# A change to a kernel

A Trainium2 kernel in Tile for eight cores. Each change is traced through the code before it is run; then its result is given, and at the end why.

## The reference

~~~python
import jax, jax.numpy as jnp
from jax import lax
import numpy as np
D_MODEL = 1024
BATCH = 1
SEQ = 512
DEPTH = 1
MIX_WIDTH = D_MODEL
CONV_WIDTH = D_MODEL // 2
CONV_GROUPS = 8
CONV_GROUP_DIM = CONV_WIDTH // CONV_GROUPS
CONV_KSIZE = 31
GMLP_WIDTH = MIX_WIDTH - CONV_WIDTH
GMLP_HEADS = 8
GMLP_HEAD_DIM = GMLP_WIDTH // GMLP_HEADS
CHUNK = 128
N_GROUPS = 4
EXPERTS_PER_GROUP = 8
N_EXPERTS = N_GROUPS * EXPERTS_PER_GROUP
TOP_K_INNER = 2
D_EXPERT = D_MODEL // 4
N_MOD = 6
EPS = 1e-6
kernel_name = "hybrid_conv_gmlp_hmoe_block"
def rms_norm(x, g):
    xf = x.astype(jnp.float32)
    y = xf * lax.rsqrt(jnp.mean(xf * xf, axis=-1, keepdims=True) + EPS)
    return (y * g.astype(jnp.float32)).astype(x.dtype)
def layer_norm(x, g, b):
    xf = x.astype(jnp.float32)
    mu = jnp.mean(xf, axis=-1, keepdims=True)
    var = jnp.mean(jnp.square(xf - mu), axis=-1, keepdims=True)
    y = (xf - mu) * lax.rsqrt(var + EPS)
    return (y * g.astype(jnp.float32) + b.astype(jnp.float32)).astype(x.dtype)
def modulate(h, shift, scale):
    return h * (1 + scale[:, None, :]) + shift[:, None, :]
def conv_module(z, w_dw, b_dw, ln_g, ln_b):
    a, g = jnp.split(z, 2, axis=-1)
    y = a * jax.nn.sigmoid(g)
    y = lax.conv_general_dilated(
        y, w_dw[:, None, :].astype(y.dtype), window_strides=(1,),
        padding=((CONV_KSIZE - 1, 0),),
        dimension_numbers=("NWC", "WIO", "NWC"),
        feature_group_count=CONV_WIDTH) + b_dw
    B, S, _ = y.shape
    y = layer_norm(y.reshape(B, S, CONV_GROUPS, CONV_GROUP_DIM), ln_g, ln_b)
    return jax.nn.silu(y.reshape(B, S, CONV_WIDTH))
def chunked_sgu(z, ln_g, ln_b, w_s, b_s):
    u, v = jnp.split(jax.nn.gelu(z), 2, axis=-1)
    B, S, _ = u.shape
    v = v.reshape(B, S // CHUNK, CHUNK, GMLP_HEADS, GMLP_HEAD_DIM)
    v = layer_norm(v, ln_g, ln_b)
    w = w_s * jnp.tril(jnp.ones((CHUNK, CHUNK), dtype=w_s.dtype))
    mixed = jnp.einsum("hts,bcshd->bcthd", w, v) + b_s.T[None, None, :, :, None]
    return u * mixed.reshape(B, S, GMLP_WIDTH)
def hier_moe(h, w_coarse, b_coarse, w_fine, b_fine, w_gate, w_up, w_down):
    B, S, D = h.shape
    t = h.reshape(B * S, D)
    coarse_p = jax.nn.softmax((t @ w_coarse + b_coarse).astype(jnp.float32), axis=-1)
    grp = jnp.argmax(coarse_p, axis=-1)
    p_grp = jnp.max(coarse_p, axis=-1)
    fine_logits = (jnp.einsum("td,gde->tge", t, w_fine) + b_fine).astype(jnp.float32)
    fine_sel = jnp.take_along_axis(fine_logits, grp[:, None, None], axis=1)[:, 0]
    fine_p = jax.nn.softmax(fine_sel, axis=-1)
    top_v, top_i = lax.top_k(fine_p, TOP_K_INNER)
    top_v = top_v / jnp.sum(top_v, axis=-1, keepdims=True)
    inner = jnp.sum(jax.nn.one_hot(top_i, EXPERTS_PER_GROUP, dtype=jnp.float32) * top_v[..., None], axis=1)
    gates = (jax.nn.one_hot(grp, N_GROUPS, dtype=jnp.float32)[:, :, None]
             * (p_grp[:, None, None] * inner[:, None, :])).reshape(B * S, N_EXPERTS).astype(h.dtype)
    y = jnp.zeros_like(t)
    for e in range(N_EXPERTS):
        hid = jax.nn.silu(t @ w_gate[e]) * (t @ w_up[e])
        y = y + gates[:, e:e + 1] * (hid @ w_down[e])
    return y.reshape(B, S, D)
def setup_float32(seed: int = 0) -> dict:
    key = jax.random.key(0)
    ks = jax.random.split(key, 24)
    f32 = jnp.float32
    L, D = DEPTH, D_MODEL
    n = lambda k, shape, s: jax.random.normal(k, shape, f32) * s
    return {
        "x": n(ks[0], (BATCH, SEQ, D), 1.0),
        "c": n(ks[1], (BATCH, D), 1.0),
        "w_ada": n(ks[2], (L, D, N_MOD * D), 0.5 * D ** -0.5),
        "b_ada": n(ks[3], (L, N_MOD * D), 0.01),
        "g_mix": 1.0 + n(ks[4], (L, D), 0.02),
        "w_in": n(ks[5], (L, D, 2 * MIX_WIDTH), D ** -0.5),
        "conv_w": n(ks[6], (L, CONV_KSIZE, CONV_WIDTH), CONV_KSIZE ** -0.5),
        "conv_b": n(ks[7], (L, CONV_WIDTH), 0.01),
        "conv_ln_g": 1.0 + n(ks[8], (L, CONV_GROUPS, CONV_GROUP_DIM), 0.02),
        "conv_ln_b": n(ks[9], (L, CONV_GROUPS, CONV_GROUP_DIM), 0.01),
        "sgu_ln_g": 1.0 + n(ks[10], (L, GMLP_HEADS, GMLP_HEAD_DIM), 0.02),
        "sgu_ln_b": n(ks[11], (L, GMLP_HEADS, GMLP_HEAD_DIM), 0.01),
        "sgu_w": n(ks[12], (L, GMLP_HEADS, CHUNK, CHUNK), CHUNK ** -0.5),
        "sgu_b": 1.0 + n(ks[13], (L, GMLP_HEADS, CHUNK), 0.1),
        "w_out": n(ks[14], (L, MIX_WIDTH, D), MIX_WIDTH ** -0.5),
        "g_ffn": 1.0 + n(ks[15], (L, D), 0.02),
        "w_coarse": n(ks[16], (L, D, N_GROUPS), D ** -0.5),
        "b_coarse": n(ks[17], (L, N_GROUPS), 0.01),
        "w_fine": n(ks[18], (L, N_GROUPS, D, EXPERTS_PER_GROUP), D ** -0.5),
        "b_fine": n(ks[19], (L, N_GROUPS, EXPERTS_PER_GROUP), 0.01),
        "w_gate": n(ks[20], (L, N_EXPERTS, D, D_EXPERT), D ** -0.5),
        "w_up": n(ks[21], (L, N_EXPERTS, D, D_EXPERT), D ** -0.5),
        "w_down": n(ks[22], (L, N_EXPERTS, D_EXPERT, D), D_EXPERT ** -0.5),
        "g_final": 1.0 + n(ks[23], (D,), 0.02),
    }
def reference_float32(x, c, w_ada, b_ada, g_mix, w_in, conv_w, conv_b, conv_ln_g, conv_ln_b,
              sgu_ln_g, sgu_ln_b, sgu_w, sgu_b, w_out, g_ffn, w_coarse, b_coarse,
              w_fine, b_fine, w_gate, w_up, w_down, g_final):
    c_act = jax.nn.silu(c)
    for l in range(DEPTH):
        mod = c_act @ w_ada[l] + b_ada[l]
        sh1, sc1, gt1, sh2, sc2, gt2 = jnp.split(mod, N_MOD, axis=-1)
        h = modulate(rms_norm(x, g_mix[l]), sh1, sc1)
        z = h @ w_in[l]
        z_conv = z[..., :2 * CONV_WIDTH]
        z_sgu = z[..., 2 * CONV_WIDTH:]
        y_conv = conv_module(z_conv, conv_w[l], conv_b[l], conv_ln_g[l], conv_ln_b[l])
        y_sgu = chunked_sgu(z_sgu, sgu_ln_g[l], sgu_ln_b[l], sgu_w[l], sgu_b[l])
        mix = jnp.concatenate([y_conv, y_sgu], axis=-1) @ w_out[l]
        x = x + gt1[:, None, :] * mix
        h = modulate(rms_norm(x, g_ffn[l]), sh2, sc2)
        x = x + gt2[:, None, :] * hier_moe(h, w_coarse[l], b_coarse[l], w_fine[l], b_fine[l],
                                           w_gate[l], w_up[l], w_down[l])
    return rms_norm(x, g_final)
_drawn_inputs = setup_float32
def setup_float32(seed=0):
    import zlib
    import numpy as np
    out = dict(_drawn_inputs(seed))
    spreads = {}
    factors = {'b_ada': 4.465,
     'g_mix': 7.957,
     'conv_b': 8.0,
     'conv_ln_g': 8.0,
     'conv_ln_b': 64.0,
     'sgu_ln_g': 8.0,
     'sgu_ln_b': 8.0,
     'sgu_b': 3.194,
     'g_ffn': 5.961,
     'b_coarse': 8.0,
     'b_fine': 8.0,
     'g_final': 8.541}
    for name, (base, spread) in spreads.items():
        noise = np.random.default_rng([zlib.crc32(name.encode()), seed]).standard_normal(out[name].shape)
        drawn = base * np.exp(spread * noise) if base else spread * noise
        out[name] = __import__('jax').numpy.asarray(drawn.astype(out[name].dtype))
    for name, factor in factors.items():
        out[name] = (out[name] * factor).astype(out[name].dtype)
    return out
def setup_inputs():
    return {k: jnp.asarray(v).astype(jnp.bfloat16) for k, v in setup_float32(0).items()}
def reference(**inputs):
    out = reference_float32(**{k: v.astype(jnp.float32) for k, v in inputs.items()})
    return jax.tree.map(lambda v: v.astype(jnp.bfloat16), out)
~~~

## The kernel

This version passes the check below. Parts that the changes do not touch are left out, as marked.

~~~python
from concourse import mybir
import concourse.bass as bass
from concourse.replica_groups import get_cc_xor_peer_info
F32 = mybir.dt.float32
BF = mybir.dt.bfloat16
F16 = mybir.dt.float16
ALU = mybir.AluOpType
ACT = mybir.ActivationFunctionType
AX = mybir.AxisListType
GROUPS = [list(range(8))]
ALL8 = ("core_a", "core_b", "hbm")
EPS = 1e-6
W = 96
WIN = (0, 32, 128, 160)
CAP = 64
FULL = 128
WIDE = 1.3359375
def input_shard_spec():
    return {
        "c": (None, ALL8),
        "w_ada": (None, ALL8, None),
        "conv_w": (None, None, ALL8),
        "conv_b": (None, ALL8),
        "conv_ln_g": (None, ALL8, None),
        "conv_ln_b": (None, ALL8, None),
        "sgu_ln_g": (None, ALL8, None),
        "sgu_ln_b": (None, ALL8, None),
        "sgu_w": (None, ALL8, None, None),
        "sgu_b": (None, ALL8, None),
    }
def kernel(tc, ins, outs):
    nc = tc.nc
    with tc.sbuf_pool(name="sb", bufs=1) as P, tc.psum_pool(name="ps", bufs=8) as PP:
        with tc.manual_schedule(engines={mybir.EngineType.PE, mybir.EngineType.Activation, mybir.EngineType.DVE, mybir.EngineType.SP}):
            body(tc, nc, P, PP, ins, outs)
def body(tc, nc, P, PP, ins, outs):
    V, A, T, G, SP = nc.vector, nc.scalar, nc.tensor, nc.gpsimd, nc.sync
    def ps(shape, dt=F32):
        return PP.tile(shape, dt, name="ps", tag="p")
    def exchange(dst, src, stream, **pattern):
        with tc.collective(replica_groups=GROUPS, shared_outs=[dst], sems=1, stream=stream) as cc:
            (r,) = cc.sems
            inc = cc.remote_dma_broadcast_einops(dst, src, remote_sem=r, **pattern)
            cc.wait_inc(r, inc, acquire=[dst])
    def after(later, first):
        tc.add_manual_dep(later.ins, first.ins.name, mybir.DependencyInfo(mybir.DependencyClass.Sync, mybir.DependencyReason.DATA), reason="order")
    c_sb = P.tile([128, 1], BF, name="c_sb")
    SP.dma_start(out=c_sb[:], in_=ins["c"][0].unsqueeze(1))
    ada = P.tile([128, 6144], BF, name="ada", tag="t4")
    SP.dma_start(out=ada[:, 0:2048], in_=ins["w_ada"][0, :, 0:2048])
    stA = P.tile([128, 128], BF, name="stA")
    A.dma_start(out=stA[0:48, :], in_=ins["b_ada"][0].rearrange("(a b) -> a b", b=128))
    A.dma_start(out=stA[48:56, :], in_=ins["g_mix"][0].rearrange("(a b) -> a b", b=128))
    x_sb = P.tile([128, 4, 1024], BF, name="x_sb", tag="t1")
# ... lines 55 to 57 left out
    identf = P.tile([128, 128], F32, name="identf")
    V.memset(identf[:], 1.0)
    G.affine_select(out=identf[:], in_=identf[:], pattern=[[1, 128]], compare_op=ALU.is_equal, fill=0.0, base=0, channel_multiplier=-1)
    stB = P.tile([128, 128], BF, name="stB")
    V.memset(stB[:], 0.0)
    stW = P.tile([32, 64], BF, name="stW")
    G.dma_start(out=stW[0:31], in_=ins["conv_w"][0])
    sw = P.tile([128, 128], BF, name="sw")
    G.dma_start(out=sw[:], in_=ins["sgu_w"][0, 0])
    betab = P.tile([128, 64], BF, name="betab")
    G.dma_start(out=betab[:], in_=ins["sgu_ln_b"][0, 0].partition_broadcast(128))
    sb_row = P.tile([1, 128], BF, name="sb_row")
    G.dma_start(out=sb_row[:], in_=ins["sgu_b"][0])
    cb_row = P.tile([1, 64], BF, name="cb_row")
# ... lines 72 to 75 left out
    stC = P.tile([8, 128], BF, name="stC")
    brow = P.tile([1, 36], BF, name="brow")
    gfr = P.tile([64, 1024], BF, name="gfr")
    sg = P.tile([128, 1], F32, name="sg")
# ... lines 80 to 83 left out
    ones = P.tile([128, 128], BF, name="ones")
    V.memset(ones[:], 1.0)
    wz = P.tile([128, 512], BF, name="wz")
    V.memset(wz[:], 0.0)
    def warm(n):
        p = ps([128, 512])
        for i in range(n):
            T.matmul(p[:], lhsT=wz[:, 0:128], rhs=wz[:], start=True, stop=True)
    warm(8)
    mhalf = P.tile([128, 4], F32, name="mhalf")
    V.memset(mhalf[:], -0.5)
    ident = P.tile([128, 128], BF, name="ident")
    V.tensor_copy(out=ident[:], in_=identf[:])
    ca = P.tile([128, 1], F32, name="ca")
    V.tensor_tensor(out=ca[:], in0=sg[:], in1=c_sb[:], op=ALU.mult)
    chl = P.tile([128, 2], BF, name="chl")
    V.tensor_copy(out=chl[:, 0:1], in_=ca[:])
    V.tensor_tensor(out=chl[:, 1:2], in0=ca[:], in1=chl[:, 0:1], op=ALU.subtract)
    stp = ps([128, 56], BF)
    T.transpose(stp[:], stA[0:56, :], ident[0:56, 0:56])
    cols1 = P.tile([128, 56], F32, name="cols1")
    V.tensor_copy(out=cols1[:], in_=stp[:])
    ident16 = P.tile([128, 128], F16, name="ident16")
    V.tensor_copy(out=ident16[:], in_=identf[:])
    ident2 = P.tile([128, 64], F32, name="ident2")
    V.tensor_tensor(out=ident2[:], in0=identf[:, 0:64], in1=identf[:, 64:128], op=ALU.add)
    def partial_mm(lo, n, name):
        p = ps([128, n, 2])
        for m in range(n):
            T.matmul(p[:, m, :], lhsT=ada[:, (lo + m) * 128:(lo + m + 1) * 128], rhs=chl[:], start=True, stop=True)
        return p
    def partial_send(p, n, name, stream):
        mine = P.tile([128, n], F32, name=name + "_mine")
        red = V.tensor_reduce(out=mine[:], in_=p[:], axis=AX.X, op=ALU.add)
        every = P.tile([128, 8, n], F32, name=name + "_every")
        exchange(every[:], mine[:], stream, repeat="R p m -> S p R m")
        return every, red
    def partial_sum(every, lo, n, name):
        mod = P.tile([128, n], F32, name=name)
        V.tensor_reduce(out=mod[:], in_=every[:].rearrange("p r m -> p m r"), axis=AX.X, op=ALU.add)
        V.tensor_tensor(out=mod[:], in0=mod[:], in1=cols1[:, lo:lo + n], op=ALU.add)
        return mod
# ... lines 126 to 129 left out
    wi = P.tile([128, 8, 4, 64], BF, name="wi", tag="u0")
# ... lines 131 to 136 left out
    wrb = P.tile([128, 8, 36], BF, name="wrb")
    wo = P.tile([128, 8, 1024], BF, name="wo", tag="wo")
    wg = P.tile([128, 4, 8, 256], BF, name="wg")
    wu = P.tile([128, 4, 8, 256], BF, name="wu")
    wd = P.tile([128, 4, 2, 1024], BF, name="wd")
# ... lines 142 to 147 left out
        wo_d.append(SP.dma_start(out=wo[64 * h:64 * h + 64], in_=ins["w_out"][0, 512 * h:512 * h + 512].rearrange("(r p) n -> p r n", p=64)))
    for e in range(4):
        ex_d.append(SP.dma_start(out=wg[:, e], in_=ins["w_gate"][0, bass.ds(pid + 8 * e, 1)].rearrange("e (k p) f -> p (e k) f", p=128)))
        ex_d.append(SP.dma_start(out=wu[:, e], in_=ins["w_up"][0, bass.ds(pid + 8 * e, 1)].rearrange("e (k p) f -> p (e k) f", p=128)))
        ex_d.append(SP.dma_start(out=wd[:, e], in_=ins["w_down"][0, bass.ds(pid + 8 * e, 1)].rearrange("e (k p) f -> p (e k) f", p=128)))
    xT = P.tile([128, 8, 512], BF, name="xT", tag="t2")
    ssx = P.tile([128, 4], F32, name="ssx")
    junk = P.tile([128, 2, 1024], BF, name="junk", tag="u1")
    def xsq(a, eng):
        if eng is A:
            A.activation(junk[:, 0, :], x_sb[:, a, :], ACT.Square, scale=1.0 / 32, accum_out=ssx[:, a:a + 1])
        else:
            eng.scalar_tensor_tensor(out=junk[:, 1, :], in0=x_sb[:, a, :], scalar=1.0 / 1024, in1=x_sb[:, a, :], op0=ALU.mult, op1=ALU.mult, accum_out=ssx[:, a:a + 1])
    vx = P.tile([128, 4], F32, name="vx")
    rsx = P.tile([128, 4], F32, name="rsx")
    rsb = P.tile([128, 512], F32, name="rsb")
    def xT_half(h):
        for kk in range(2):
            p = ps([128, 4, 256], BF)
            for j in range(4):
                for a in range(2):
                    T.transpose(p[:, j, a * 128:(a + 1) * 128], x_sb[:, 2 * h + a, (4 * kk + j) * 128:(4 * kk + j + 1) * 128], ident[:])
            if kk:
                A.copy(xT[:, 4 * kk:4 * kk + 4, h * 256:(h + 1) * 256], p[:])
            else:
                V.tensor_copy(out=xT[:, 4 * kk:4 * kk + 4, h * 256:(h + 1) * 256], in_=p[:])
    def x_rs(h):
        c = slice(2 * h, 2 * h + 2)
        V.tensor_scalar(vx[:, c], ssx[:, c], EPS, None, op0=ALU.add)
        return G.tensor_tensor(out=rsx[:, c], in0=vx[:, c], in1=mhalf[:, 0:2], op=ALU.pow)
    def x_rsb(h):
        prb = ps([128, 256])
        for a in range(2):
            T.matmul(prb[:, a * 128:(a + 1) * 128], lhsT=rsx[:, 2 * h + a:2 * h + a + 1].to_broadcast([128, 128]), rhs=identf[:], start=True, stop=True)
        A.copy(rsb[:, 256 * h:256 * h + 256], prb[:])
# ... lines 183 to 192 left out
    s1 = P.tile([128, 8], F32, name="s1")
    V.scalar_tensor_tensor(out=s1[:], in0=mod1[:, 8:16], scalar=1.0, in1=cols1[:, 48:56], op0=ALU.add, op1=ALU.mult)
    sh1 = P.tile([128, 8, 2], BF, name="sh1")
    V.tensor_copy(out=sh1[:, :, 0], in_=mod1[:, 0:8])
    V.tensor_tensor(out=sh1[:, :, 1], in0=mod1[:, 0:8], in1=sh1[:, :, 0], op=ALU.subtract)
    whl = P.tile([128, 8, 2, 256], BF, name="whl", tag="t3")
    wiF = wi[:].rearrange("p k s c -> p k (s c)")
    cz = P.tile([128, 2], F32, name="cz")
    def w_hi(eng, t, k):
        cs = slice(t * 128, (t + 1) * 128)
        if eng is A:
            A.activation(whl[:, k, 0, cs], wiF[:, k, cs], ACT.Copy, scale=s1[:, k:k + 1])
        else:
            V.tensor_scalar(whl[:, k, 0, cs], wiF[:, k, cs], s1[:, k:k + 1], None, op0=ALU.mult)
    def w_lo(eng, t, k):
        cs = slice(t * 128, (t + 1) * 128)
        eng.scalar_tensor_tensor(out=whl[:, k, 1, cs], in0=wiF[:, k, cs], scalar=s1[:, k:k + 1], in1=whl[:, k, 0, cs], op0=ALU.mult, op1=ALU.subtract)
    def w_lo_pool(t):
        cs = slice(t * 128, (t + 1) * 128)
        tmp = P.tile([128, 3, 128], F32, name=f"wtmp{t}")
        G.tensor_tensor(out=tmp[:], in0=wiF[:, 5:8, cs], in1=s1[:, 5:8].unsqueeze(2).to_broadcast([128, 3, 128]), op=ALU.mult)
        G.tensor_tensor(out=whl[:, 5:8, 1, cs], in0=tmp[:], in1=whl[:, 5:8, 0, cs], op=ALU.subtract)
# ... lines 215 to 223 left out
    def zc(t):
        pc = ps([128, 2])
        for k in range(8):
            T.matmul(pc[:], lhsT=wiF[:, k, t * 128:(t + 1) * 128], rhs=sh1[:, k, :], start=(k == 0), stop=(k == 7))
        return pc
    def zmm(t, h, mid=None):
        p = ps([128, 256])
        for k in range(8):
            if k == 2 and mid:
                mid()
            for hl in range(2):
                T.matmul(p[:], lhsT=whl[:, k, hl, t * 128:(t + 1) * 128], rhs=xT[:, k, 256 * h:256 * h + 256], start=(k == 0 and hl == 0), stop=(k == 7 and hl == 1))
        return p
    yc = P.tile([128, 544], F16, name="yc")
    V.memset(yc[:, 0:30], 0.0)
    sgm = P.tile([64, 512], F32, name="sgm")
    gvu = P.tile([128, 512], F32, name="gvu")
    z1 = P.tile([128, 512], F32, name="z1")
    z2 = P.tile([128, 512], F32, name="z2")
    def z1_ev(h, p):
        s = slice(256 * h, 256 * h + 256)
        V.tensor_tensor(out=z1[:, s], in0=p[:], in1=rsb[:, s], op=ALU.mult)
        A.activation(sgm[:, s], z1[64:128, s], ACT.Sigmoid, bias=cz[64:128, 0:1])
    def yc_ev(h):
        s = slice(256 * h, 256 * h + 256)
        V.scalar_tensor_tensor(out=yc[0:64, 30 + 256 * h:286 + 256 * h], in0=z1[0:64, s], scalar=cz[0:64, 0:1], in1=sgm[:, s], op0=ALU.add, op1=ALU.mult)
        V.tensor_copy(out=yc[64:128, 29 + 256 * h:285 + 256 * h], in_=yc[0:64, 30 + 256 * h:286 + 256 * h])
    def z2_ev(h, p):
        s = slice(256 * h, 256 * h + 256)
        V.tensor_tensor(out=z2[:, s], in0=p[:], in1=rsb[:, s], op=ALU.mult)
        A.activation(gvu[:, s], z2[:, s], ACT.Gelu_apprx_tanh, bias=cz[:, 1:2])
# ... lines 255 to 261 left out
    V.tensor_reduce(out=cz[:, 0:1], in_=pc[:], axis=AX.X, op=ALU.add)
    rsx1_i = x_rs(1)
    wt = P.tile([128, 2, 16], F32, name="wt")
    V.memset(wt[:], 0.0)
    V.tensor_copy(out=wt[0:64, 0, :], in_=stw[0:64, 0:31:2])
    V.tensor_copy(out=wt[64:128, 0, 0:15], in_=stw[64:128, 1:31:2])
    V.tensor_copy(out=wt[0:64, 1, 1:16], in_=stw[0:64, 1:31:2])
    V.tensor_copy(out=wt[64:128, 1, :], in_=stw[64:128, 0:31:2])
    dg = P.tile([128, 16, 2, 64], BF, name="dg")
# ... lines 271 to 276 left out
    swm = P.tile([128, 128], BF, name="swm")
# ... lines 278 to 283 left out
    cols2 = P.tile([128, 48], F32, name="cols2")
    V.tensor_copy(out=cols2[:], in_=stq[:, 0:48])
    swT = P.tile([128, 128], BF, name="swT")
    V.tensor_copy(out=swT[:], in_=pw[:])
# ... lines 288 to 299 left out
    b2 = P.tile([128, 128], F32, name="b2")
    V.tensor_copy(out=b2[64:128], in_=pb2[64:128])
    def group_norm(p, out, nm, act=False):
        st = P.tile([128, 2, 6], F32, name="bnst" + nm)
        mv = P.tile([128, 2, 2], F32, name="bnmv" + nm)
# ... lines 305 to 308 left out
        rs = P.tile([128, 2], F32, name="bnrs" + nm)
        ve = P.tile([128, 2], F32, name="bnve" + nm)
        V.tensor_scalar(ve[:], mv[:, :, 1], EPS, None, op0=ALU.add)
        G.tensor_tensor(out=rs[:], in0=ve[:], in1=mhalf[:, 0:2], op=ALU.pow)
        if act:
            nb = P.tile([128, 2], F32, name="bnnb" + nm)
        def apply():
            if act:
                V.scalar_tensor_tensor(out=nb[:], in0=mv[:, :, 0], scalar=-1.0, in1=rs[:], op0=ALU.mult, op1=ALU.mult)
            for a in range(2):
                if act:
                    A.activation(out[:, a, :], p[:, a, :], ACT.Identity, bias=nb[:, a:a + 1], scale=rs[:, a:a + 1])
                else:
                    V.tensor_scalar(out[:, a, :], p[:, a, :], mv[:, a, 0:1], rs[:, a:a + 1], op0=ALU.subtract, op1=ALU.mult)
        return apply
    yT = P.tile([128, 512], F32, name="yT")
    ysend = P.tile([128, 8, 2, 64], BF, name="ysend")
    vh = P.tile([128, 4, 64], F16, name="vh")
    mx = P.tile([128, 4, 128], F32, name="mx")
    ch = P.tile([128, 4, 64], F32, name="ch")
    def v_tr(h):
        pv = ps([128, 2, 64])
        for a in range(2):
            T.transpose(pv[:, a, :], gvu[0:64, (2 * h + a) * 128:(2 * h + a + 1) * 128], identf[0:64, 0:64])
        return pv
    def conv(h):
        pcv = ps([128, 2, 64])
        T.matmul(pcv[:], lhsT=ones[0:1, :], rhs=cb_row[:].unsqueeze(1).to_broadcast([1, 2, 64]), start=True, stop=False)
        for i in range(16):
            c = 256 * h + 2 * i
            T.matmul(pcv[:], lhsT=yc[:, c:c + 256:2], rhs=dg[:, i], start=False, stop=(i == 15))
        return pcv
    def sgu_mm(h):
        pm = ps([128, 2, 128])
        for a in range(2):
            T.matmul(pm[64:128, a, :], lhsT=vh[:, 2 * h + a, :], rhs=swT[:], start=True, stop=True)
        return pm
    def sgu_ev(h, pm):
        s = slice(256 * h, 256 * h + 256)
        V.scalar_tensor_tensor(out=mx[64:128, 2 * h:2 * h + 2], in0=pm[64:128], scalar=cols2[64:128, 31:32],
                               in1=b2[64:128].unsqueeze(1).to_broadcast([64, 2, 128]), op0=ALU.mult, op1=ALU.add)
        mxs = mx[64:128, 2 * h:2 * h + 2].rearrange("p a t -> p (a t)")
        yTv = yT[64:128, s].rearrange("p (s q) -> p s q", s=4)
        hi, lo = ysend[64:128, 4 * h:4 * h + 4, 0, :], ysend[64:128, 4 * h:4 * h + 4, 1, :]
        V.tensor_tensor(out=yT[64:128, s], in0=mxs, in1=gvu[64:128, s], op=ALU.mult)
        V.tensor_tensor(out=hi, in0=mxs.rearrange("p (s q) -> p s q", s=4), in1=gvu[64:128, s].rearrange("p (s q) -> p s q", s=4), op=ALU.mult)
        return lambda E: E.tensor_tensor(out=lo, in0=yTv, in1=hi, op=ALU.subtract)
    def conv_tr(h):
        pct = ps([128, 256])
        for a in range(2):
            T.transpose(pct[0:64, a:256:2], ch[:, 2 * h + a, :], identf[:])
        return pct
    def conv_out(h, pct):
        s = slice(256 * h, 256 * h + 256)
        yTv = yT[0:64, s].rearrange("p (s q) -> p s q", s=4)
        hi, lo = ysend[0:64, 4 * h:4 * h + 4, 0, :], ysend[0:64, 4 * h:4 * h + 4, 1, :]
        A.activation(hi, pct[0:64].rearrange("p (s q) -> p s q", s=4), ACT.Silu, bias=cols2[0:64, 32:33], scale=cols2[0:64, 31:32])
        A.activation(yT[0:64, s], pct[0:64], ACT.Silu, bias=cols2[0:64, 32:33], scale=cols2[0:64, 31:32])
        return lambda E: E.tensor_tensor(out=lo, in0=yTv, in1=hi, op=ALU.subtract)
# ... lines 368 to 370 left out
    V.tensor_reduce(out=cz[:, 1:2], in_=pc[:], axis=AX.X, op=ALU.add)
# ... lines 372 to 374 left out
    wr = P.tile([128, 8, 36], F32, name="wr")
    V.tensor_copy(out=wr[:], in_=wrb[:])
    onesf = P.tile([1, 64], F32, name="onesf")
    V.memset(onesf[:], 1.0)
    browf = P.tile([1, 36], F32, name="browf")
    V.tensor_copy(out=browf[:], in_=brow[:])
# ... lines 381 to 383 left out
    st1 = P.tile([128, 4, 6], F32, name="st1")
    mv1 = P.tile([128, 4, 2], F32, name="mv1")
    for a in range(2):
        V.bn_stats(out=st1[:, a, :], in_=pc1[:, a, :])
    for a in range(2):
        V.bn_stats(out=st1[:, 2 + a, :], in_=pv[0][:, a, :])
    for a in range(4):
        V.bn_aggr(out=mv1[:, a, :], in_=st1[:, a, :])
    ve1 = P.tile([128, 4], F32, name="ve1")
    V.tensor_scalar(ve1[:], mv1[:, :, 1], EPS, None, op0=ALU.add)
    rs1 = P.tile([128, 4], F32, name="rs1")
    G.tensor_tensor(out=rs1[:], in0=ve1[:], in1=mhalf[:, 0:4], op=ALU.pow)
    z2_ev(1, p2b)
    nb1 = P.tile([128, 2], F32, name="nb1")
    V.scalar_tensor_tensor(out=nb1[:], in0=mv1[:, 0:2, 0], scalar=-1.0, in1=rs1[:, 0:2], op0=ALU.mult, op1=ALU.mult)
# ... lines 399 to 402 left out
    pre = P.tile([128, 1], F32, name="pre")
# ... lines 404 to 424 left out
    s2 = P.tile([128, 8], F32, name="s2")
    V.scalar_tensor_tensor(out=s2[:], in0=mod2[:, 16:24], scalar=1.0, in1=cols2[:, 40:48], op0=ALU.add, op1=ALU.mult)
    sh2 = mod2[:, 8:16]
    prc = ps([64, 36])
    for k in range(8):
        T.matmul(prc[:], lhsT=mod2[:, 8 + k:9 + k].to_broadcast([128, 64]), rhs=wr[:, k, :], start=(k == 0), stop=False)
    T.matmul(prc[:], lhsT=onesf[:], rhs=browf[:], start=False, stop=True)
    yr = P.tile([128, 8, 2, 64], BF, name="yr")
    exchange(yr[:], ysend[:], "s1", rearrange="R p S h q -> S p R h q")
    xTo = P.tile([128, 8, 64], F32, name="xTo")
    V.tensor_copy(out=xTo[:], in_=xT[:, :, bass.ds(vpid * 64, 64)])
    x1a = P.tile([128, 8, 64], F32, name="x1a")
    g2b = P.tile([128, 8, 2], BF, name="g2b")
    V.tensor_copy(out=g2b[:, :, 0], in_=mod2[:, 24:32])
    V.tensor_tensor(out=g2b[:, :, 1], in0=mod2[:, 24:32], in1=g2b[:, :, 0], op=ALU.subtract)
    tri = P.tile([128, 128], BF, name="tri")
    G.memset(tri[:], 1.0)
    G.affine_select(out=tri[:], in_=tri[:], pattern=[[1, 128]], compare_op=ALU.is_ge, fill=0.0, base=0, channel_multiplier=-1)
    iota16 = P.tile([128, 256], F16, name="iota16")
    G.iota(iota16[:], pattern=[[1, 256]], base=1, channel_multiplier=0, allow_small_or_imprecise_dtypes=True)
    iotap = P.tile([128, 2], F32, name="iotap")
    G.iota(iotap[:], pattern=[[128, 2]], base=1, channel_multiplier=1, allow_small_or_imprecise_dtypes=True)
    gcst = P.tile([128, 4, 4], F32, name="gcst")
    sgn = P.tile([128, 4, 4], F32, name="sgn")
    rks = P.tile([128, 4, 5], F32, name="rks")
    V.memset(rks[:], -float(CAP))
    rnd = P.tile([128, 1], F32, name="rnd")
    V.memset(rnd[:], 0.0)
    room = P.tile([128, 6], F32, name="room")
    V.memset(room[:, 0:4], WIDE * W + 0.5)
    V.memset(room[:, 4:6], WIDE * 128 + 0.5)
    steps = P.tile([128, 7], F32, name="steps")
    for k in range(7):
        V.memset(steps[:, k:k + 1], WIDE * CAP * (k + 1) + 0.5)
    for g, b in enumerate((0.0, 129.0, 128.0, 257.0)):
        V.memset(gcst[:, :, g:g + 1], b)
        V.memset(sgn[:, :, g:g + 1], -1.0 if g % 2 else 1.0)
    hd = P.tile([128, 4, 2, 128], BF, name="hd")
    V.memset(hd[:], 0.0)
    selq = P.tile([128, 16], F32, name="selq")
    V.tensor_reduce(out=selq[:], in_=identf[:].rearrange("p (r q) -> p q r", q=16), axis=AX.X, op=ALU.add)
    sel = P.tile([128, 4, 64], BF, name="sel")
    V.memset(sel[:], 0.0)
    for i in range(4):
        V.tensor_copy(out=sel[:, i, i:64:4], in_=selq[:])
    x1 = P.tile([128, 8, 64], F32, name="x1")
    at = P.tile([128, 8, 64], F32, name="at")
    ab = P.tile([128, 8, 64], BF, name="ab")
    al = P.tile([128, 4, 64], BF, name="al")
    sq = P.tile([128, 8, 64], BF, name="sq")
    hh = P.tile([128, 2, 4, 512], BF, name="hh")
# ... lines 476 to 512 left out
    def plmm(k):
        T.matmul(pl[:], lhsT=at[:, k, :], rhs=wr[:, k, :], start=False, stop=(k == 7))
    def post(h):
        ha = P.tile([64, 512], BF, name=f"ha{h}")
# ... lines 517 to 531 left out
        def send():
            if h:
                after(A.copy(ha[:], p[:]), gt_i)
            exchange(hh[:, h], ha[:], f"h{h}", repeat="R (q i) d -> S (R q) i d", sizes=dict(i=4))
# ... lines 536 to 540 left out
    rc = P.tile([64, 36], F32, name="rc")
    V.tensor_copy(out=rc[:], in_=prc[:])
    send_h1 = post(1)
    def small(n, name):
        return P.tile([64, n], F32, name=name)
    gt = P.tile([64, 8, 5], F32, name="gt")
    rs2 = small(1, "rs2")
    ve2 = small(1, "ve2")
    V.tensor_scalar(ve2[:], pss[:], EPS, None, op0=ALU.add)
    G.tensor_tensor(out=rs2[:], in0=ve2[:], in1=mhalf[0:64, 0:1], op=ALU.pow)
    L0 = P.tile([64, 36], F32, name="L0")
    V.tensor_copy(out=L0[:], in_=pl[:])
    L = P.tile([64, 36], F32, name="L")
    V.scalar_tensor_tensor(out=L[:], in0=L0[:], scalar=rs2[:], in1=rc[:], op0=ALU.mult, op1=ALU.add)
    V.tensor_copy(out=gt[:, :, 4], in_=rs2[:].to_broadcast([64, 8]))
    Lf = L[:, 4:36].rearrange("p (g e) -> p e g", g=4)
    cm = small(1, "cm")
    V.tensor_reduce(out=cm[:], in_=L[:, 0:4], axis=AX.X, op=ALU.max)
    tops = P.tile([64, 4, 8], F32, name="tops")
    for g in range(2):
        V.max(out=tops[:, g, :], in_=L[:, 4 + 8 * g:12 + 8 * g])
    oh = small(4, "oh")
    oh_i = V.tensor_scalar(oh[:], L[:, 0:4], cm[:], None, op0=ALU.is_equal)
    for g in range(2, 4):
        V.max(out=tops[:, g, :], in_=L[:, 4 + 8 * g:12 + 8 * g])
    fm = P.tile([64, 8, 4], F32, name="fm")
    V.tensor_tensor(out=fm[:], in0=Lf, in1=oh[:].unsqueeze(1).to_broadcast([64, 8, 4]), op=ALU.mult)
    msk = P.tile([64, 8, 4], F32, name="msk")
    V.tensor_tensor(out=msk[:], in0=Lf, in1=tops[:, :, 1].unsqueeze(1).to_broadcast([64, 8, 4]), op=ALU.is_ge)
    fs = small(8, "fs")
    V.tensor_reduce(out=fs[:], in_=fm[:], axis=AX.X, op=ALU.add)
    gt_i = V.tensor_tensor(out=gt[:, :, 0:4], in0=msk[:], in1=oh[:].unsqueeze(1).to_broadcast([64, 8, 4]), op=ALU.mult)
    top = small(8, "top")
    V.max(out=top[:], in_=fs[:])
    gr = P.tile([128, 4, 5], F32, name="gr")
    exchange(gr[:], gt[:], "s3", rearrange="R (q i) S g -> S (R q) i g", sizes=dict(i=4))
    send_h1()
    irs = small(1, "irs")
    V.tensor_tensor(out=irs[:], in0=ve2[:], in1=rs2[:], op=ALU.mult)
    cd = small(4, "cd")
    V.tensor_scalar(cd[:], L[:, 0:4], cm[:], None, op0=ALU.subtract)
    ct = small(4, "ct")
    A.activation(ct[:], cd[:], ACT.Tanh, scale=0.5)
    d21 = small(1, "d21")
    V.tensor_tensor(out=d21[:], in0=top[:, 1:2], in1=top[:, 0:1], op=ALU.subtract)
    t21 = small(1, "t21")
    A.activation(t21[:], d21[:], ACT.Tanh, scale=0.5)
    num = small(4, "num")
    V.tensor_scalar(num[:], ct[:], 1.0, None, op0=ALU.add)
    den = small(4, "den")
    V.tensor_scalar(den[:], ct[:], -1.0, 1.0, op0=ALU.mult, op1=ALU.add)
    V.reciprocal(den[:], den[:])
    sm = small(1, "sm")
    V.scalar_tensor_tensor(out=num[:], in0=num[:], scalar=1.0, in1=den[:], op0=ALU.mult, op1=ALU.mult, accum_out=sm[:])
    for d in ex_d[3:6]:
        after(d, first_wo)
    for d in ex_d[6:8]:
        after(d, gt_i)
    pg = small(1, "pg")
    ph = small(1, "ph")
    w12 = small(2, "w12")
    ia = small(8, "ia")
    ib = small(8, "ib")
    gt2 = P.tile([64, 8, 4], F32, name="gt2")
    mks = P.tile([128, 4, 4], BF, name="mks")
    mk_i = V.tensor_tensor(out=mks[:], in0=gr[:, :, 0:4], in1=sgn[:], op=ALU.mult)
    V.tensor_scalar(ph[:], t21[:], 0.5, 0.5, op0=ALU.mult, op1=ALU.add)
    V.reciprocal(pg[:], sm[:])
    V.tensor_scalar(pg[:], pg[:], irs[:], None, op0=ALU.mult)
    cnt6 = P.tile([128, 4, 6], BF, name="cnt6")
    G.tensor_tensor(out=cnt6[:, :, 0:2], in0=gr[:, :, 0:4:2], in1=gr[:, :, 1:4:2], op=ALU.add)
    G.tensor_scalar(cnt6[:, :, 2:6], gr[:, :, 0:4], WIDE, None, op0=ALU.mult)
    x1h = P.tile([64, 1024], BF, name="x1h")
    x1l = P.tile([64, 1024], BF, name="x1l")
    x1f = P.tile([64, 1024], F32, name="x1f", tag="xg")
# ... lines 616 to 624 left out
    pcn = pc2[:, 16:22]
    T.matmul(pr, lhsT=tri[:], rhs=mks[:], start=True, stop=False)
    for i in range(3):
        T.matmul(pr[:, i + 1:4, :], lhsT=ones[:], rhs=mks[:, i:i + 1, :].to_broadcast([128, 3 - i, 4]), start=False, stop=(i == 2))
    for i in range(4):
        T.matmul(pcn, lhsT=ones[:], rhs=cnt6[:, i, :], start=(i == 0), stop=(i == 3))
    g2row = P.tile([128, 1024], F32, name="g2row", tag="g2")
    for h in range(2):
        p = ps([128, 512])
        for j in range(4):
            for i in range(2):
                T.matmul(p[:, j * 128:(j + 1) * 128], lhsT=g2b[:, 4 * h + j, i:i + 1].to_broadcast([128, 128]), rhs=ident[:], start=(i == 0), stop=(i == 1))
        A.copy(g2row[:, h * 512:(h + 1) * 512], p[:])
    rg = P.tile([128, 4, 4], F32, name="rg")
    V.tensor_tensor(out=rg[:], in0=pr, in1=gcst[:], op=ALU.add)
    V.tensor_tensor(out=rks[:, :, 0:4], in0=pr, in1=mks[:], op=ALU.mult)
    mxc = P.tile([128, 1], F32, name="mxc")
    V.tensor_reduce(out=mxc[:], in_=pcn, axis=AX.X, op=ALU.max)
    V.tensor_tensor(out=rg[:], in0=rg[:], in1=gr[:, :, 0:4], op=ALU.mult)
    rk = P.tile([128, 4], F32, name="rk")
    V.tensor_reduce(out=rk[:], in_=rks[:], axis=AX.X, op=ALU.add)
    V.tensor_tensor(out=w12[:, 1:2], in0=pg[:], in1=ph[:], op=ALU.mult)
    lim = P.tile([128, 1], F32, name="lim")
    V.tensor_scalar(lim[:], mxc[:], FULL + 0.5, 1024.0, op0=ALU.is_le, op1=ALU.mult)
    pos = P.tile([128, 4], F32, name="pos")
    V.tensor_reduce(out=pos[:], in_=rg[:], axis=AX.X, op=ALU.add)
    V.tensor_tensor(out=w12[:, 0:1], in0=pg[:], in1=w12[:, 1:2], op=ALU.subtract)
    rsl = P.tile([128, 4], F32, name="rsl")
    V.scalar_tensor_tensor(out=rsl[:], in0=rk[:], scalar=lim[:], in1=gr[:, :, 4], op0=ALU.is_le, op1=ALU.mult)
    S = P.tile([128, 4, 256], F16, name="S")
    def one_hot(i):
        V.tensor_scalar(S[:, i, :], iota16[:], pos[:, i:i + 1], rsl[:, i:i + 1], op0=ALU.is_equal, op1=ALU.mult)
# ... lines 657 to 661 left out
    V.tensor_tensor(out=ia[:], in0=ia[:], in1=ib[:], op=ALU.add)
    one_hot(3)
    gt2_i = V.tensor_tensor(out=gt2[:], in0=ia[:].unsqueeze(2).to_broadcast([64, 8, 4]), in1=oh[:].unsqueeze(1).to_broadcast([64, 8, 4]), op=ALU.mult)
    for d in ex_d[8:]:
        after(d, gt2_i)
    pos16 = P.tile([128, 4], F16, name="pos16")
    V.scalar_tensor_tensor(out=pos16[:], in0=rk[:], scalar=lim[:], in1=pos[:], op0=ALU.is_le, op1=ALU.mult)
    gg = P.tile([128, 4, 4], F32, name="gg")
    exchange(gg[:], gt2[:], "s4", rearrange="R (q i) S g -> S (R q) i g", sizes=dict(i=4))
    after(G.tensor_tensor(out=x1l[:], in0=x1f[:], in1=x1h[:], op=ALU.subtract), gt2_i)
    X = P.tile([128, 8, 256], BF, name="X", tag="t1")
    def dispatch(between=None):
        for mg in range(2):
            pp = [ps([128, 256]) for _ in range(4)]
            for i, j in [(a, b) for a in range(4) for b in range(4)] if mg == 0 else [(a, b) for b in range(4) for a in range(4)]:
                T.matmul(pp[j][:], lhsT=hh[:, mg, i, j * 128:(j + 1) * 128], rhs=S[:, i, :], start=(i == 0), stop=(i == 3))
            for j in range(4):
                m = 4 * mg + j
                if j % 2:
                    A.activation(X[:, m, :], pp[j][:], ACT.Identity, bias=sh2[:, m:m + 1])
                else:
                    V.tensor_scalar(X[:, m, :], pp[j][:], sh2[:, m:m + 1], None, op0=ALU.add)
            if mg == 0 and between:
                between()
    more = P.tile([128, 1], F32, name="more")
    more_i = P.tile([128, 1], mybir.dt.int32, name="more_i")
    bigc = P.tile([128, 1], F32, name="bigc")
    over = P.tile([128, 7], F32, name="over")
    wc = P.tile([128, 4], F32, name="wc")
    rw = P.tile([128, 6], F32, name="rw")
    tight = P.tile([128, 1], F32, name="tight")
    capx = P.tile([128, 1], F32, name="capx")
    gr16 = P.tile([128, 4, 4], F16, name="gr16")
    gr16_i = []
    def between():
        V.tensor_copy(out=wc[:], in_=pcn[:, 2:6])
        gr16_i.append(V.tensor_copy(out=gr16[:], in_=gg[:]))
    dispatch(between)
    V.tensor_reduce(out=bigc[:], in_=wc[:], axis=AX.X, op=ALU.max)
    V.tensor_scalar(rw[:, 0:4], wc[:], WIDE * CAP, 0.0, op0=ALU.subtract, op1=ALU.max)
    V.tensor_scalar(over[:], steps[:], bigc[:], None, op0=ALU.is_lt)
    V.tensor_tensor(out=rw[:, 4:6], in0=rw[:, 0:4:2], in1=rw[:, 1:4:2], op=ALU.add)
    V.tensor_reduce(out=more[:], in_=over[:], axis=AX.X, op=ALU.add)
    V.tensor_tensor(out=rw[:], in0=rw[:], in1=room[:], op=ALU.is_gt)
    V.scalar_tensor_tensor(out=more[:], in0=lim[:], scalar=1.0, in1=more[:], op0=ALU.is_lt, op1=ALU.mult)
    V.tensor_reduce(out=tight[:], in_=rw[:], axis=AX.X, op=ALU.max)
    V.tensor_scalar(rw[:, 0:1], tight[:], 7.0, 1.0, op0=ALU.mult, op1=ALU.add)
    V.tensor_scalar(capx[:], tight[:], -1024.0, 1024.0 + CAP, op0=ALU.mult, op1=ALU.add)
    V.tensor_tensor(out=more[:], in0=more[:], in1=rw[:, 0:1], op=ALU.min)
    mores = P.tile([128, 8, 1], F32, name="mores")
    exchange(mores[:], more[:], "s5", repeat="R p m -> S p R m")
    yeh = [P.tile([128, 2, 512], BF, name=f"ye{h}", tag=t) for h, t in ((0, "t2"), (1, "ye1"))]
    def gate_up(e):
        p = ps([128, 4, W])
        for t in range(4):
            w = wg if t < 2 else wu
            for k in range(8):
                T.matmul(p[:, t, :], lhsT=w[:, e, k, (t % 2) * 128:(t % 2 + 1) * 128], rhs=X[:, k, WIN[e]:WIN[e] + W], start=(k == 0), stop=(k == 7))
        return p
    sls = [P.tile([128, 2, W], F32, name=f"sl{e}") for e in range(4)]
    ugs = [P.tile([128, 2, W], F32, name=f"ug{e}") for e in range(4)]
    def hidden(e, p):
        sl, ug = sls[e], ugs[e]
        A.activation(sl[:], p[:, 0:2, :], ACT.Silu)
        V.tensor_tensor(out=ug[:], in0=p[:, 2:4, :], in1=grow[:, e:e + 1, :].to_broadcast([128, 2, W]), op=ALU.mult)
        o = WIN[e] % 128
        V.tensor_tensor(out=hd[:, e, :, o:o + W], in0=ug[:], in1=sl[:], op=ALU.mult)
    def down(ye):
        for h, cc in ((0, 0), (0, 1), (1, 0), (1, 1)):
            p = ps([128, 512])
            for j in range(4):
                e, f = 2 * cc + j // 2, j % 2
                T.matmul(p[:], lhsT=hd[:, e, f, :], rhs=wd[:, e, f, h * 512:(h + 1) * 512], start=(j == 0), stop=(j == 3))
            V.tensor_tensor(out=ye[h][:, cc, :], in0=p[:], in1=g2row[:, h * 512:(h + 1) * 512], op=ALU.mult)
    grow = P.tile([128, 4, W], F32, name="grow")
    ST = P.tile([128, 2, 512], BF, name="ST")
    def experts(ST, ye):
        pgr = ps([128, 4, W])
        for e in range(4):
            for i in range(4):
                T.matmul(pgr[:, e, :], lhsT=gr16[:, i, e:e + 1].to_broadcast([128, 128]), rhs=S[:, i, WIN[e]:WIN[e] + W], start=(i == 0), stop=(i == 3))
        A.copy(grow[:], pgr[:])
        pe = gate_up(0)
        ppb = ps([128, 512])
        for i in range(4):
            T.matmul(ppb[:, i * 128:(i + 1) * 128], lhsT=pos16[:, i:i + 1].to_broadcast([128, 128]), rhs=ident16[:], start=True, stop=True)
        for cc in range(2):
            V.tensor_scalar(ST[:, cc, :], ppb[:], iotap[:, cc:cc + 1], None, op0=ALU.is_equal)
        hidden(0, pe)
        for e in range(1, 4):
            hidden(e, gate_up(e))
        down(ye)
    experts(ST[:], yeh)
    V.tensor_reduce(out=more_i[:], in_=mores[:].rearrange("p r m -> p (r m)"), axis=AX.X, op=ALU.max)
    PIECES = ((0, 256), (256, 256), (512, 256), (768, 256))
    yoa = P.tile([128, 4096], BF, name="yoa", tag="t3")
    ysa = [P.tile([128, 2048], BF, name=f"ys{h}", tag=f"u{h}") for h in range(2)]
    yo = [yoa[:, 4 * lo:4 * lo + 4 * n].rearrange("p (i d) -> p i d", i=4) for lo, n in PIECES]
    ys = [ysa[lo // 512][:, 4 * (lo % 512):4 * (lo % 512) + 4 * n].rearrange("p (i d) -> p i d", i=4) for lo, n in PIECES]
    def combine(k, ys, ST, ye, add):
        lo, n = PIECES[k]
        pp = [ps([128, n]) for _ in range(4)]
        if add:
            for i in range(4):
                T.matmul(pp[i][:], lhsT=ident[:], rhs=ys[:, i, :], start=True, stop=False)
        for cc in range(2):
            for i in range(4):
                T.matmul(pp[i][:], lhsT=ST[:, cc, i * 128:(i + 1) * 128], rhs=ye[lo // 512][:, cc, lo % 512:lo % 512 + n], start=(cc == 0 and not add), stop=(cc == 1))
        for i in range(4):
            p = pp[i]
            if i % 2 == k % 2:
                A.copy(ys[:, i, :], p[:])
            else:
                V.tensor_copy(out=ys[:, i, :], in_=p[:])
    for k in range(4):
        combine(k, ys[k], ST[:], yeh, False)
        exchange(yo[k], ys[k], f"y{k}", rearrange="R (S q) i d -> S (R q) i d", sizes=dict(q=16))
    oga = P.tile([128, 4, 4, 256], BF, name="oga", tag="t4")
# ... lines 780 to 782 left out
    xg = P.tile([64, 1024], F32, name="xg", tag="xg")
    fo = P.tile([64, 4, 256], BF, name="fo")
    ss = P.tile([64, 5], F32, name="ss")
    V.memset(ss[:, 4:5], EPS)
    jk = P.tile([64, 2, 512], BF, name="jk")
# ... lines 788 to 802 left out
        V.tensor_reduce(out=s3[:], in_=ss[:], axis=AX.X, op=ALU.add)
        G.tensor_tensor(out=rs3[:], in0=s3[:], in1=mhalf[0:64, 0:1], op=ALU.pow)
        V.tensor_tensor(out=xg[:, hs], in0=p[:], in1=gfr[:, hs], op=ALU.mult)
# ... lines 806 to 812 left out
    def gather_to_first(stream):
        with tc.collective(replica_groups=GROUPS, shared_outs=[oga[:]], sems=4, stream=stream) as cc:
            for arm in tc.SwitchCoreId([mybir.EngineType.Pool]):
# ... lines 816 to 822 left out
                if rank == 0:
                    inc = sum(bin(get_cc_xor_peer_info(base + r, r, node_id_4=node).peer_dma_mask).count("1") for r in range(8))
                    for k in range(4):
                        cc.wait_inc(cc.sems[k], inc, acquire=[oga[:, k]])
        for k in range(4):
            SP.dma_start(out=op[:, :, k * 256:(k + 1) * 256], in_=oga[:, k])
    finish(lambda: gather_to_first("o"))
    rounds = nc.values_load(more_i[0:1, 0:1], min_val=0, max_val=7, skip_runtime_bounds_check_because="a sum of seven comparisons is within 0 and 7")
    with tc.If(rounds):
        with tc.For_i(0, rounds) as _:
            sg4 = P.tile([128, 4], F32, name="sg4")
            b4 = P.tile([128, 4], F32, name="b4")
            V.tensor_reduce(out=sg4[:], in_=mks[:], axis=AX.X, op=ALU.add)
            V.tensor_tensor(out=rg[:], in0=gr[:, :, 0:4], in1=gcst[:], op=ALU.mult)
            V.tensor_reduce(out=b4[:], in_=rg[:], axis=AX.X, op=ALU.add)
            t4 = P.tile([128, 4], F32, name="rrank")
            V.tensor_scalar(t4[:], rk[:], rnd[:], None, op0=ALU.subtract)
            v4 = P.tile([128, 4], F32, name="v4")
            V.tensor_scalar(v4[:], t4[:], 1.0, None, op0=ALU.is_ge)
            V.scalar_tensor_tensor(out=v4[:], in0=t4[:], scalar=capx[:], in1=v4[:], op0=ALU.is_le, op1=ALU.mult)
            V.scalar_tensor_tensor(out=v4[:], in0=lim[:].to_broadcast([128, 4]), scalar=1.0, in1=v4[:], op0=ALU.is_lt, op1=ALU.mult)
            V.tensor_tensor(out=pos[:], in0=t4[:], in1=sg4[:], op=ALU.mult)
            V.tensor_tensor(out=pos[:], in0=pos[:], in1=b4[:], op=ALU.add)
            V.tensor_tensor(out=pos[:], in0=pos[:], in1=v4[:], op=ALU.mult)
            for i in range(4):
                V.tensor_scalar(S[:, i, :], iota16[:], pos[:, i:i + 1], gr[:, i, 4:5], op0=ALU.is_equal, op1=ALU.mult)
            V.tensor_copy(out=pos16[:], in_=pos[:])
            dispatch()
            experts(ST[:], yeh)
            for k in range(4):
                combine(k, ys[k], ST[:], yeh, True)
            V.tensor_tensor(out=rnd[:], in0=rnd[:], in1=capx[:], op=ALU.add)
        for k in range(4):
            exchange(yo[k], ys[k], f"y{k}", rearrange="R (S q) i d -> S (R q) i d", sizes=dict(q=16))
        finish(lambda: gather_to_first("o2"))
~~~

## The check

Each version is built for the chip and then run in the instruction-level simulator with its race detector on. The run must end, and the outputs must be finite and agree with the reference within bounds. A version can fail by a data race, a semaphore race, a deadlock, NaN or inf, wrong values, a read of memory that it has not written, or a refusal by the build. The simulator fills memory that was never written with NaN and refuses most reads of bytes that still belong to an earlier tile. Tile gives a tile its slot at its first write; tiles of one tag take their slots in the order in which the code first writes them, while other ready work may be reordered; a deadlock over slots is found when the kernel is built.

## Change 1, to the kernel above

~~~diff
--- before.py
+++ after.py
@@ -12,8 +12,8 @@
 EPS = 1e-6
 W = 96
 WIN = (0, 32, 128, 160)
-CAP = 64
-FULL = 128
+CAP = 32
+FULL = 50
 WIDE = 1.3359375
 def input_shard_spec():
     return {
@@ -451,7 +451,7 @@
     rnd = P.tile([128, 1], F32, name="rnd")
     V.memset(rnd[:], 0.0)
     room = P.tile([128, 6], F32, name="room")
-    V.memset(room[:, 0:4], WIDE * W + 0.5)
+    V.memset(room[:, 0:4], WIDE * 10 + 0.5)
     V.memset(room[:, 4:6], WIDE * 128 + 0.5)
     steps = P.tile([128, 7], F32, name="steps")
     for k in range(7):
@@ -688,23 +688,35 @@
     bigc = P.tile([128, 1], F32, name="bigc")
     over = P.tile([128, 7], F32, name="over")
     wc = P.tile([128, 4], F32, name="wc")
+    nev = P.tile([128, 2], F32, name="nev")
+    bnd = P.tile([128, 2], F32, name="bnd")
+    half = P.tile([128, 2], F32, name="half")
+    V.memset(half[:, 0:1], 0.5)
+    V.memset(half[:, 1:2], 128.5)
+    brd = P.tile([128, 1], F32, name="brd")
+    gsum = P.tile([128, 4], F32, name="gsum")
     rw = P.tile([128, 6], F32, name="rw")
     tight = P.tile([128, 1], F32, name="tight")
     capx = P.tile([128, 1], F32, name="capx")
-    gr16 = P.tile([128, 4, 4], F16, name="gr16")
+    gr16 = P.tile([128, 4], F16, name="gr16")
     gr16_i = []
     def between():
         V.tensor_copy(out=wc[:], in_=pcn[:, 2:6])
-        gr16_i.append(V.tensor_copy(out=gr16[:], in_=gg[:]))
+        V.tensor_reduce(out=gsum[:], in_=gg[:], axis=AX.X, op=ALU.add)
+        gr16_i.append(V.tensor_copy(out=gr16[:], in_=gsum[:]))
     dispatch(between)
     V.tensor_reduce(out=bigc[:], in_=wc[:], axis=AX.X, op=ALU.max)
     V.tensor_scalar(rw[:, 0:4], wc[:], WIDE * CAP, 0.0, op0=ALU.subtract, op1=ALU.max)
+    V.tensor_scalar(nev[:], wc[:, 0:4:2], 1.0 / WIDE, None, op0=ALU.mult)
+    V.tensor_scalar(brd[:], lim[:], float(CAP), None, op0=ALU.add)
     V.tensor_scalar(over[:], steps[:], bigc[:], None, op0=ALU.is_lt)
     V.tensor_tensor(out=rw[:, 4:6], in0=rw[:, 0:4:2], in1=rw[:, 1:4:2], op=ALU.add)
     V.tensor_reduce(out=more[:], in_=over[:], axis=AX.X, op=ALU.add)
+    V.tensor_scalar(bnd[:], nev[:], brd[:], None, op0=ALU.min)
     V.tensor_tensor(out=rw[:], in0=rw[:], in1=room[:], op=ALU.is_gt)
     V.scalar_tensor_tensor(out=more[:], in0=lim[:], scalar=1.0, in1=more[:], op0=ALU.is_lt, op1=ALU.mult)
     V.tensor_reduce(out=tight[:], in_=rw[:], axis=AX.X, op=ALU.max)
+    V.tensor_tensor(out=bnd[:], in0=bnd[:], in1=half[:], op=ALU.add)
     V.tensor_scalar(rw[:, 0:1], tight[:], 7.0, 1.0, op0=ALU.mult, op1=ALU.add)
     V.tensor_scalar(capx[:], tight[:], -1024.0, 1024.0 + CAP, op0=ALU.mult, op1=ALU.add)
     V.tensor_tensor(out=more[:], in0=more[:], in1=rw[:, 0:1], op=ALU.min)
@@ -718,12 +730,13 @@
             for k in range(8):
                 T.matmul(p[:, t, :], lhsT=w[:, e, k, (t % 2) * 128:(t % 2 + 1) * 128], rhs=X[:, k, WIN[e]:WIN[e] + W], start=(k == 0), stop=(k == 7))
         return p
+    ugs = [P.tile([128, 2, W], F32, name=f"ug{e}") for e in range(4)]
     sls = [P.tile([128, 2, W], F32, name=f"sl{e}") for e in range(4)]
-    ugs = [P.tile([128, 2, W], F32, name=f"ug{e}") for e in range(4)]
     def hidden(e, p):
         sl, ug = sls[e], ugs[e]
         A.activation(sl[:], p[:, 0:2, :], ACT.Silu)
-        V.tensor_tensor(out=ug[:], in0=p[:, 2:4, :], in1=grow[:, e:e + 1, :].to_broadcast([128, 2, W]), op=ALU.mult)
+        io = iota16[:, WIN[e]:WIN[e] + W].unsqueeze(1).to_broadcast([128, 2, W])
+        V.scalar_tensor_tensor(out=ug[:], in0=io, scalar=bnd[:, e // 2:e // 2 + 1], in1=p[:, 2:4, :], op0=ALU.is_gt if e % 2 else ALU.is_le, op1=ALU.mult)
         o = WIN[e] % 128
         V.tensor_tensor(out=hd[:, e, :, o:o + W], in0=ug[:], in1=sl[:], op=ALU.mult)
     def down(ye):
@@ -733,21 +746,19 @@
                 e, f = 2 * cc + j // 2, j % 2
                 T.matmul(p[:], lhsT=hd[:, e, f, :], rhs=wd[:, e, f, h * 512:(h + 1) * 512], start=(j == 0), stop=(j == 3))
             V.tensor_tensor(out=ye[h][:, cc, :], in0=p[:], in1=g2row[:, h * 512:(h + 1) * 512], op=ALU.mult)
-    grow = P.tile([128, 4, W], F32, name="grow")
-    ST = P.tile([128, 2, 512], BF, name="ST")
+    grow = P.tile([128, 512], F32, name="grow")
+    ST = P.tile([128, 2, 512], F16, name="ST")
     def experts(ST, ye):
-        pgr = ps([128, 4, W])
-        for e in range(4):
+        pe = gate_up(0)
+        hidden(0, pe)
+        pgr = ps([128, 512])
+        ppb = ps([128, 512])
+        for p, v in ((pgr, gr16), (ppb, pos16)):
             for i in range(4):
-                T.matmul(pgr[:, e, :], lhsT=gr16[:, i, e:e + 1].to_broadcast([128, 128]), rhs=S[:, i, WIN[e]:WIN[e] + W], start=(i == 0), stop=(i == 3))
+                T.matmul(p[:, i * 128:(i + 1) * 128], lhsT=v[:, i:i + 1].to_broadcast([128, 128]), rhs=ident16[:], start=True, stop=True)
         A.copy(grow[:], pgr[:])
-        pe = gate_up(0)
-        ppb = ps([128, 512])
-        for i in range(4):
-            T.matmul(ppb[:, i * 128:(i + 1) * 128], lhsT=pos16[:, i:i + 1].to_broadcast([128, 128]), rhs=ident16[:], start=True, stop=True)
         for cc in range(2):
-            V.tensor_scalar(ST[:, cc, :], ppb[:], iotap[:, cc:cc + 1], None, op0=ALU.is_equal)
-        hidden(0, pe)
+            V.scalar_tensor_tensor(out=ST[:, cc, :], in0=ppb[:], scalar=iotap[:, cc:cc + 1], in1=grow[:], op0=ALU.is_equal, op1=ALU.mult)
         for e in range(1, 4):
             hidden(e, gate_up(e))
         down(ye)
@@ -847,6 +858,9 @@
             for i in range(4):
                 V.tensor_scalar(S[:, i, :], iota16[:], pos[:, i:i + 1], gr[:, i, 4:5], op0=ALU.is_equal, op1=ALU.mult)
             V.tensor_copy(out=pos16[:], in_=pos[:])
+            V.tensor_scalar(brd[:], rnd[:], float(CAP), None, op0=ALU.add)
+            V.tensor_scalar(bnd[:], nev[:], brd[:], capx[:], op0=ALU.subtract, op1=ALU.min)
+            V.tensor_tensor(out=bnd[:], in0=bnd[:], in1=half[:], op=ALU.add)
             dispatch()
             experts(ST[:], yeh)
             for k in range(4):
~~~

### Trace

1. The hunks, in order.
- Constants: `CAP` 64 to 32, `FULL` 128 to 50. They feed `rks`, `steps`, `lim`, `rw`, `capx`.
- `room[:, 0:4]`: from `WIDE * W + 0.5` to `WIDE * 10 + 0.5`.
- New F32 tiles `nev`, `bnd`, `half` [128,2], `brd` [128,1], `gsum` [128,4]; `gr16` shrinks to [128,4]; `between` reduces `gg` into `gsum`; four new DVE instructions form `bnd`.
- `sls` and `ugs` swap lines; `hidden` replaces the gate by a comparison of `iota16` with `bnd`.
- `grow` becomes [128,512], `ST` becomes F16; `experts` broadcasts gates by token and puts them into `ST`. PSUM tag "p", two tiles.
- The loop recomputes `brd` and `bnd` before `dispatch()`.

2. Column layout. `gcst` holds 0, 129, 128, 257 and `sgn` alternates. A token of rank r therefore gets pos r (e=0), 129-r (e=1), 128+r (e=2), 257-r (e=3). `iota16` holds column+1. Windows start at 0, 32, 128, 160 and are 96 wide, so e=0 and e=1 overlap in columns 32 to 95. Previously a per-expert `grow` zeroed the other expert's columns. Does the comparison do the same?

3. First pass, no overflow: `lim` is 1024 when `mxc` <= 50.5, so a pair sum is at most 50 and a count at most 37 (37*1.3359=49.4, 38 gives 50.8). `brd`=1056, `nev`=wc/WIDE=n0. With n0=30, n1=20, `bnd[0]`=30.5: e=0 keeps iota 1..30, e=1 keeps 31 and up, its tokens being at 109..128. For n2=30, `bnd[1]`=158.5: e=2 keeps 129..158, e=3 the rest. The rounding in 1/WIDE is far below 0.5. Separation holds.

4. First pass with overflow: `lim`=0, `brd`=32. `rk` is rank-32 through the -CAP column, and `rsl` and `pos16` keep rk<=0, thus ranks 1..32. With n0=45, `bnd[0]`=32.5; e=0 keeps 1..32 and odd tokens lie at 97..128. Both ranges are inside their windows.

5. Do the loop rounds reach every token? `more` counts k with WIDE*32*(k+1)+0.5 < WIDE*n: n=32 gives 0, n=33 gives 1, n=65 gives 2. `tight` is 1 when n-32 is at least 11 (14.70 > 13.86; 10 gives 13.36) or a pair's remainder exceeds 128. Not tight: `capx`=1056, one round takes at most 10 tokens per expert. Tight: `capx`=32 and up to seven rounds.

6. Round one, n0=70, tight: `rnd`=0, `brd`=32, `bnd`=min(38,32)+0.5=32.5; ranks 33..64 become t4 1..32. Round two: `rnd`=32, `brd`=64, `bnd`=min(6,32)+0.5=6.5; t4 is 1..6. For n0=20 `bnd` is -11.5, so e=0 keeps none and e=1 all. For n2=20 it is 116.5, below 129. A finished non-tight core has `rnd`=1056, t4 negative, `v4`=0, `pos`=0; `S` and `ST` are then all zero. A core with `lim`=1024 also gets `v4`=0. The last possible trip, the seventh, ends at rank 32+7*32=256.

7. That ceiling was 512 before. Can an expert exceed 256 of 512 tokens? The mean is 512*2/32=32. Biases are small beside token-dependent logits (`b_coarse` about 0.08, with normalised tokens scaled by about 6). The exact routing is not computable by hand, but eight times the mean is very unlikely. A residual numerical risk, not a finding.

8. Is gating after `down` equivalent? A token picks one group through `oh`, and this core owns one expert per group, so at most one of the four `gg` entries is the token's gate; `gsum` is that gate. `g2row` scales output columns, and the gate scales a token row, so they commute. `ST[:, cc, t]` = (pos16[t]==iotap)*gate[t]. Tokens outside the pass have pos16=0 while `iotap` begins at 1. Unused columns now give nonzero but finite `ye`, from X=`sh2`, and `ST` is zero there. `hd` outside the windows stays zero from its memset, so no NaN enters.

9. Broadcast matmuls: lhsT `v[:, i:i+1]` widened to 128 and rhs `ident16` give p[m, 128i+n]=v[n,i], for i=0 columns 0..127, for i=3 columns 384..511. Token (partition n, index i) lands at column 128i+n, which `combine` slices as `i * 128`. Each of `pgr` and `ppb` is 512 fp32, exactly one 2 KiB bank. Each slice is start=True, stop=True with disjoint columns; clearing bits of the others harms nothing since nothing accumulates later, and the Trainium skill's PSUM page says only bits are cleared.

10. Operand legality. `hidden`: in0 is `iota16` F16 in SBUF, scalar `bnd` F32 in SBUF, in1 PSUM `p`: one PSUM tensor, as that page requires. Shapes are [128,2,96] on all. `ST`: in0 PSUM `ppb`, in1 SBUF `grow`, scalar `iotap`. All start at partition 0, so no quadrant mismatch arises. The loop's `tensor_scalar` has two pointer scalars, `brd` and `capx`, both F32; the Trainium skill's VectorE page asks for one dtype. F16 `ST` against BF `ye` is a pair of 2-byte floats, as `hh` against `S` already is in `dispatch`. Gate rounding to F16 already happened in `gr16`, so `ST` adds none.

11. First reads. `half` columns 0 and 1 are both memset before `bnd` adds them. `wc` and `gr16` are written in `between`, called inside `dispatch(between)` ahead of `nev` and `experts`. `lim` precedes `brd`. `grow` is wholly written by `A.copy` before `ST`. `brd`, `bnd` and `nev` are DVE-only, and Tile orders their same-engine reads and writes. `rw[:, 0:1]` is overwritten only after `tight` has reduced it. `gr16_i` still receives a DVE instruction.

12. Slots and queues. PE: gate_up(0), pgr, ppb, gate_up(1). ACT: Silu(0), copy of `pgr`, Silu(1). DVE: hidden(0), two `ST` writes, hidden(1). `hidden(0)` releases its bank without needing `pgr`; `ST` needs ACT's copy, which stands right after Silu(0). Three live tiles of eight close no cycle. `bnd` precedes `hidden(0)` on DVE.

13. Space: `grow` adds 512 B, the five small tiles about 160 B, `ST` stays at 2048 B. Growth is small and the total cannot be formed from the printed lines.

14. The mean pair sum is 64, above 50, so the loop will probably run. Its second exchanges, `finish` and `gather_to_first("o2")` are untouched; `finish` and `gather_to_first` are partly left out. `ys` is re-accumulated through `ident` into fresh banks, with source and writes tracked by Tile. Nothing printed shows an unordered access.

15. Weighing. The riskiest new access is `hidden`'s mask, since a wrong boundary would mix two experts' columns in `down`; `V.tensor_scalar(bnd[:], nev[:], brd[:], capx[:], ...)`, with the first-pass minimum, closes it on every trip tried. Residual risk lies in the 256-token ceiling and the likely executed overflow path with its partly unseen `finish`. The forecast is a pass.

Verdict before the run: it passes the check (chance of passing: 82 in 100).

### Result

The version gave wrong values.

~~~text
AssertionError: relative error 7.321308e-01 > 2e-2
assert 0.7321307658769367 < 0.02
~~~

## Trying a fix

The message gives a relative error of 0.732 against 2e-2. `pg` is multiplied by `irs`, which is `ve2 * rs2`, the token's rms, so `gg` carries gate times rms. Before the change `pgr` multiplied `gr16` by `S`, whose nonzero entries are `gr[:, :, 4]`, that is `rs2`; rms and `rs2` cancelled in `grow`. The change broadcasts `gr16` through `ident16` and puts it into `ST`, so `rs2` never enters and every token's expert output is too large by its rms. A repair can supply `rs2` per token once. The narrowing to `gr16` holds both values in the same token layout and serves the first pass and all rounds. Dropping `irs` would also do, but left-out lines may use `pg`.

~~~diff
--- before.py
+++ after.py
@@ -704,5 +704,5 @@
         V.tensor_copy(out=wc[:], in_=pcn[:, 2:6])
         V.tensor_reduce(out=gsum[:], in_=gg[:], axis=AX.X, op=ALU.add)
-        gr16_i.append(V.tensor_copy(out=gr16[:], in_=gsum[:]))
+        gr16_i.append(V.tensor_tensor(out=gr16[:], in0=gsum[:], in1=gr[:, :, 4], op=ALU.mult))
     dispatch(between)
     V.tensor_reduce(out=bigc[:], in_=wc[:], axis=AX.X, op=ALU.max)
~~~

The product restores the plain gate in `gr16`, hence in `grow` and `ST`. `gr` is complete long before `between` and is never rewritten; both inputs are [128,4] F32 in SBUF from partition 0. No tile, bank or instruction is added, since one DVE instruction replaces another. The column masks trace correctly. What could still show is an expert with more than 256 tokens, beyond seven rounds of `CAP` 32, or rounding of `ys` over several rounds. Chance of passing: 88 in 100.

The patched version passed the check.

The pass confirms that the gate lacked `rs2`; the patched version was not run on a chip. The patch cures the fault and keeps the `bnd` mask and the gating in `ST`. "Too large by its rms" says more than the lines show: the extra factor is sqrt(`ve2`), of unprinted size. That `gg` carries `pg`'s factor rests partly on left-out lines 657 to 661, which the cause did not say. The pass does not count tokens against the ceiling of 256.

## Why change 1 failed

A factor prescaled into a value for later cancelling has to be cancelled exactly once on every path that uses the value. Here `rs2` is `ve2` to the power -1/2, so `ve2 * rs2` is 1/`rs2`. Before the change `S` brought `rs2` into `pgr`: through `rsl` in `one_hot` in the first pass, and through `gr[:, i, 4:5]` in the loop. The rule comes from the code's arithmetic, so a chip would compute the same wrong factor (not run).

The trace in hindsight. Step 8 went wrong. It wrote "`gsum` is that gate" and, for the gate's scale, checked only that row scaling commutes with `g2row`. It never traced `gg` back to `pg` and `irs`.

Step 9 traced the new identity matmul correctly but did not compare its right operand with the removed one. The printed lines showed the difference: `V.tensor_copy(out=gt[:, :, 4], in_=rs2[:].to_broadcast([64, 8]))` and the removed matmul with `rhs=S[:, i, WIN[e]:WIN[e] + W]`. An `irs` multiplied into the gate is a sign that something later supplies `rs2`.

Step 15 ranked the `bnd` mask as riskiest. Its recounted examples hold, but the risk lay in the scale of the gate. Step 7's ceiling, 32+7*32=256, is still in the patched version, which passed on these inputs; their token counts are not printed. The overflow rounds, which step 14 expected to run, needed no repair of their own: they read the same `gr16`.

To carry over. When a change replaces a selection matrix by an identity in a matmul, check what values the matrix held besides 0 and 1, and whether the other operand was prescaled to cancel them.
